# A change to a kernel

A Trainium2 kernel in raw Bass. Each change is traced through the code before it is run; then its result is given, and at the end why.

## The inputs

From the reference program:

~~~python
D_MODEL = 1024
BATCH = 1
SEQ = 2048
DEPTH = 1
CTX_LEN = 256
GRID_W = 64
D_MIX = D_MODEL
HEAD_DIM = 64
D_POOL = D_MIX // 4
D_RWKV = (D_MIX - D_POOL) // 2
D_HGRN = D_MIX - D_POOL - D_RWKV
POOL_WINDOWS = (2, 4, 8, 16)
N_POOL_GROUPS = len(POOL_WINDOWS)
POOL_GROUP = D_POOL // N_POOL_GROUPS
H_RWKV = D_RWKV // HEAD_DIM
H_HGRN = D_HGRN // HEAD_DIM
LORA_W = 64
LORA_A = 64
N_DIR = 2
HGRN_CHUNK = 32
D_RWKV_IN = 3 * D_RWKV + N_DIR * (LORA_W + LORA_A)
D_IN = D_POOL + D_RWKV_IN + 2 * D_HGRN + N_DIR * D_HGRN + D_MIX
ALPHA = float((2 * DEPTH) ** 0.25)
BETA = float((8 * DEPTH) ** -0.25)
LN_EPS = 1e-5
GN_EPS = 64e-5
RMS_EPS = 1e-6
DEPTH_2 = 2
INNER = D_MODEL
A_WIDTH = INNER // 2
B_WIDTH = INNER - A_WIDTH
B_HEADS = B_WIDTH // HEAD_DIM
B_KV_HEADS = B_HEADS // 4
KV_WIDTH = B_KV_HEADS * HEAD_DIM
CONV_WIDTH = 31
Q_BLOCK = 128
ROPE_THETA = 10000.0
C_WIDTH = INNER // 2
C_GROUPS = 4
C_GROUP_DIM = C_WIDTH // C_GROUPS
D_WIDTH = INNER - C_WIDTH
NA_ROWS = 8
def setup_inputs(seed=0):
    out = dict(first_inputs(seed))
    for name, value in second_inputs(seed + 1).items():
        if name != "x":
            out[name + "_2"] = value
    return out
def setup_inputs(seed=0):
    import zlib
    import numpy as np
    out = dict(_drawn_inputs(seed))
    spreads = {}
    factors = {'ctx': 3.826,
     'c_ctx': 3.764,
     'mod_b': 3.835,
     'pool_scale': 4.452,
     'rwkv_w_up': 3.406,
     'rwkv_a0': 8.0,
     'rwkv_gn_g': 7.727,
     'rwkv_gn_b': 8.0,
     'hgrn_norm_g': 7.279,
     'ln_b': 2.872,
     'ctx_2': 4.484,
     'ab_b_ada_2': 8.0,
     'ab_norm_g_2': 8.0,
     'ab_conv_b_2': 8.0,
     'ab_ln_g_2': 8.0,
     'ab_ln_b_2': 8.0,
     'ab_q_norm_g_2': 8.0,
     'ab_k_norm_g_2': 8.0,
     'cd_b_ada_2': 8.0,
     'cd_norm_g_2': 6.981,
     'cd_rpb_2': 8.0}
    for name, (base, spread) in spreads.items():
        noise = np.random.default_rng([zlib.crc32(name.encode()), seed]).standard_normal(out[name].shape)
        drawn = base * np.exp(spread * noise) if base else spread * noise
        out[name] = jnp.asarray(drawn.astype(out[name].dtype))
    for name, factor in factors.items():
        out[name] = (out[name] * factor).astype(out[name].dtype)
    return out
~~~

## The kernel

This version passes the check below. Parts that the changes do not touch are left out, as marked.

~~~python
from contextlib import ExitStack
import numpy as np
import concourse.bass as bass
from concourse import mybir
from concourse.alu_op_type import AluOpType as ALU
F32 = mybir.dt.float32
F32R = mybir.dt.float32r
ACT = mybir.ActivationFunctionType
AX = mybir.AxisListType.X
ds = bass.ds
P = 128
D = 1024
# ... lines 13 to 17 left out
HD = 64
# ... lines 19 to 39 left out
        self.per, self.base, self.n = per, self.done + i * per, 0
# ... lines 41 to 122 left out
    W = 2 * P
# ... lines 124 to 130 left out
    CHUNKS = chunks_lat + [(SEQ, CTX)]
# ... lines 132 to 466 left out
def norm_project(nc, name, x_lat, x_ctx, mod, gain, w, out, groups, ident, eps, later=(), conv=None, rwkv=None):
    NLAT, NCTX = SEQ // P, CTX // P
    TILES = [(x_lat, n, 0, n * P) for n in range(NLAT)] + [(x_ctx, n, 1, SEQ + n * P) for n in range(NCTX)]
    N = len(TILES)
    MC = 384
    PIECES = [(l, c * MC, MC) for l in range(2) for c in range(3 * D // MC)][:12] if later else []
    PIECES += [(2, c, min(MC, 3 * D - c)) for c in range(2 * D, 3 * D, MC)] if later else []
    NX = 3
    HK = KT // 2
    CHUNKS = [(c * NT, NT) for c in range(SEQ // NT)] + [(SEQ, CTX)]
    with ExitStack() as ctx:
# ... lines 478 to 505 left out
        with ExitStack() as ctx1:
# ... lines 507 to 526 left out
            ps = [ctx1.enter_context(nc.psum_tensor(f"{name}n_tr{u}", [P, KT, P], F32)) for u in range(2)]
            if later:
# ... lines 529 to 533 left out
                mp = [ctx1.enter_context(nc.psum_tensor(f"{name}n_mod{u}", [P, NT], F32)) for u in range(2)]
# ... lines 535 to 544 left out
            with nc.Block() as block:
# ... lines 546 to 592 left out
                def _(pe):
                    def piece(q):
# ... lines 595 to 597 left out
                        for x in (2 * q, 2 * q + 1):
# ... lines 599 to 602 left out
                            mm.then_inc(mw_free, 1)
                    def early(j):
# ... lines 605 to 612 left out
                        for k in range(h * KT // SHARES, (h + 1) * KT // SHARES):
                            mm = split_product(nc, e_ps[e][c % 2][:, 0:cnt], [a[:, k, :] for a in w_part[e]],
                                               [a[:, k, t0:t0 + cnt] for a in hT], k == 0, k == KT - 1)
                        if h == SHARES - 1:
                            mm.then_inc(e_full[e], 1)
# ... lines 618 to 637 left out
                def _(act):
# ... lines 639 to 651 left out
                    def load_x(t):
                        src, n, _, _ = TILES[t]
                        act.wait_ge(xn_full, t - NX + 1)
                        act.dma_start(x[t % NX][:], src[n * P:(n + 1) * P, :]).then_inc(x_full[t % NX], 16)
# ... lines 656 to 700 left out
                    if later:
                        early_store((N - LAG - 4) // 4)
                        for c in range((N - LAG - 4 + 3) // 4, PER_TILE):
                            early_out(c)
                            if c == PER_TILE - 1:
                                act.wait_ge(w_full[1], 16)
                                nc.scalar.copy(w_part[0][0][:], w_next).then_inc(w_high, 1)
                            early_store(c)
                        act.wait_ge(e_out[0], 16 * PER_TILE)
                    else:
                        for c in range((N - LAG - 2 + 3) // 4, PER_TILE):
                            early_out(c)
                            if c == PER_TILE - 1:
                                act.wait_ge(w_full[0], 32)
                                nc.scalar.copy(w_part[0][0][:], w_sb[0][:]).then_inc(w_high, 1)
# ... lines 716 to 719 left out
                def _(pool):
# ... lines 721 to 731 left out
                    for t in range(N):
                        to = slice(TILES[t][3], TILES[t][3] + P)
# ... lines 734 to 737 left out
                        split_high(nc.gpsimd, hT[0][:, :, to], hf[t % 2][:]).then_inc(high_ready, 1)
                        pool.wait_ge(high_ready, t + 1)
                        split_low(nc.gpsimd, hT[1][:, :, to], hf[t % 2][:], hT[0][:, :, to]).then_inc(split, 1)
# ... lines 741 to 745 left out
                def _(dve):
# ... lines 747 to 772 left out
                    def biased(q):
                        dve.wait_ge(mw_free, 2 * (q + 1))
                        dve.wait_ge(bias_in[q % 3], (q // 3 + 1) * 16)
                        rows = mo[q % 3][:, 0:PIECES[q][2]]
                        for part in QUARTERS[0:3]:
                            link(nc.vector.tensor_tensor(rows, mp[q % 2][part, 0:PIECES[q][2]], rows, ALU.add))
                        nc.vector.tensor_tensor(rows, mp[q % 2][QUARTERS[3], 0:PIECES[q][2]], rows, ALU.add).then_inc(mo_full, 1)
# ... lines 780 to 786 left out
                    def half(t):
# ... lines 788 to 842 left out
        if conv:
            conv_w, conv_b, conv_out = conv
            K, R, HALF = conv_w.shape[0], conv_w.shape[0] // 2, SEQ // 2
            PARTS = [[(0, HALF, 0, HALF + R, R, 0)], [(HALF, HALF, HALF - R, SEQ, 0, 0), (SEQ, CTX, SEQ, CTX, R, HALF + 2 * R)]]
            SPAN = [HALF, HALF + 2 * R + CTX]
            PADS = [[(0, R)], [(HALF + R, HALF + 3 * R), (HALF + 3 * R + CTX, HALF + 4 * R + CTX)]]
            GROUPS = [(t, half) for t in range(4) for half in range(2)]
# ... lines 850 to 855 left out
            wt, cb = s.sb("wt", [P, 4, K]), s.sb("cb", [P, 4])
# ... lines 857 to 861 left out
        with nc.Block() as block:
            @block.sync
            def _(sp):
                def load_group(i):
                    t, half = GROUPS[i]
# ... lines 867 to 872 left out
                    for _, _, lo, hi, at, base in PARTS[half]:
                        n = hi - lo if base == 0 else hi
                        sp.dma_start(cu[i % 2][:, base + at:base + at + n], out[t * P:(t + 1) * P, lo:lo + n]).then_inc(val_in[i % 2], 16)
                        sp.dma_start(cg[:, base + at:base + at + n], out[(4 + t) * P:(5 + t) * P, lo:lo + n]).then_inc(gate_in, 16)
                def keep_taps(i):
                    t, half = GROUPS[i]
                    sp.wait_ge(tap_done, TAPS[i + 1])
                    for t0, n, _, _, _, base in PARTS[half]:
                        at = base
                        sp.dma_start(conv_out[t * P:(t + 1) * P, t0:t0 + n], cy[i % 2][:, at:at + n]).then_inc(conv_stored[i % 2], 16)
                for n in range(EARLY + 2, M):
# ... lines 884 to 886 left out
                    if conv and n == EARLY + 2:
                        for t in range(4):
                            sp.dma_start(wt[:, t, :], conv_w[:, t * P:(t + 1) * P].rearrange("k p -> p k"), allow_slow_non_contiguous=True).then_inc(taps_in, 16)
# ... lines 890 to 911 left out
            def _(pe):
                for n in range(EARLY, M):
                    pe.wait_ge(w_split, n + 1)
                    for c, (t0, cnt) in chunks(n):
                        if uses(n, c):
                            pe.wait_ge(b_free[c], uses(n, c))
                        for k in range(KT):
                            mm = split_product(nc, ps[c][:, 0:cnt], [a[:, k, :] for a in w_part[n % 2]], [a[:, k, t0:t0 + cnt] for a in hT],
                                               k == 0, k == KT - 1)
                        mm.then_inc(b_full[c], 1)
            def copy_out(eng, copy, n, mine):
                if n >= EARLY + 2:
                    eng.wait_ge(o_out[n % 2], (n - EARLY) // 2 * 16)
                for c, (t0, cnt) in chunks(n):
                    if c in mine:
                        eng.wait_ge(b_full[c], uses(n, c) + 1)
                        copy(o[n % 2][:, t0:t0 + cnt], ps[c][:, 0:cnt]).then_inc(b_free[c], 1)
            @block.vector
            def _(dve):
                def convolve(i):
                    t, half = GROUPS[i]
# ... lines 933 to 948 left out
                    for k in range(K):
                        src, dst = u[:, k:k + SPAN[half]], (cz if k % 2 else y)[:, 0:SPAN[half]]
# ... lines 951 to 955 left out
                        else:
                            dve.wait_ge(tap_done, TAPS[i] + k - 1)
                            x = nc.vector.scalar_tensor_tensor(dst, src, wt[:, t, k:k + 1], dst, ALU.mult, ALU.add)
# ... lines 959 to 963 left out
                    nc.vector.tensor_tensor(y[:, 0:SPAN[half]], y[:, 0:SPAN[half]], cz[:, 0:SPAN[half]], ALU.add).then_inc(tap_done, 1)
# ... lines 965 to 984 left out
            def _(act):
# ... lines 986 to 990 left out
                def cast_weights(n):
# ... lines 992 to 994 left out
                    nc.scalar.copy(w_part[n % 2][0][:], w_sb[n % 2][:]).then_inc(w_high, 1)
# ... lines 996 to 1010 left out
                for n in range(EARLY, 0 if conv else M):
                    copy_out(act, nc.scalar.copy, n, (1, 3))
# ... lines 1013 to 1020 left out
def out_project(nc, name, yT, zT, w, parts, kind, gain, bias):
    a = ALPHA if kind == "ln" else 1.0
    tiles = [(x_in, n, out, token0 + n * P, g) for g, (x_in, _, out, count, token0) in enumerate(parts) for n in range(count)]
    N = len(tiles)
    with ExitStack() as ctx:
# ... lines 1026 to 1050 left out
        rows = [(gate, gate_r[g]) for g, (_, gate, _, _, _) in enumerate(parts)]
        rows += [(gain, gain_r)] * (kind != "plain") + [(bias, bias_r)] * (kind == "ln")
        yv, zv, wv = (v.rearrange("(k p) t -> p k t", p=P) for v in (yT, zT, w))
        eps = 1e-5 if kind == "ln" else 1e-6
        with nc.Block() as block:
            @block.sync
            def _(sp):
                def load_yz(t):
                    cols = slice(tiles[t][3], tiles[t][3] + P)
# ... lines 1060 to 1072 left out
                for row, dst in rows:
# ... lines 1074 to 1083 left out
            def _(act):
# ... lines 1085 to 1088 left out
                for k in range(KT):
                    act.wait_ge(w_full[k], 16)
                    nc.scalar.copy(w_part[0][:, k, :], w_sb[:, k, :]).then_inc(w_high, 1)
# ... lines 1092 to 1105 left out
            def _(pe):
                def products(u, k):
                    for h in range(2):
                        mm = split_product(nc, ps[2 * u + h][:], [a[:, k, :] for a in m_part[u]],
                                           [a[:, k, h * NT:(h + 1) * NT] for a in w_part], k == 0, k == KT - 1)
                    return mm
                for u in range(2):
                    pe.wait_ge(m_split, u + 1)
                    for k in range(KT):
                        if u == 0:
                            pe.wait_ge(w_split, k + 1)
                        mm = products(u, k)
                    mm.then_inc(y_full, 1)
                with pe.Fori(0, N // 2 - 1) as i:
                    for u in range(2):
                        pe.wait_ge(m_split, i * 2 + u + 3)
                        pe.wait_ge(res_ready, i * 2 + u + 1)
                        for k in range(KT):
                            mm = products(u, k)
                        mm.then_inc(y_full, 1)
# ... lines 1126 to 1137 left out
            def _(dve):
# ... lines 1139 to 1144 left out
                def finish(t):
# ... lines 1146 to 1148 left out
                    for h in range(2):
                        c = slice(h * NT, (h + 1) * NT)
# ... lines 1151 to 1185 left out
                dve.wait_ge(rows_in, 16 * len(rows))
# ... lines 1187 to 1191 left out
class Pooling:
    ROWS, W = SEQ // HD, HD
# ... lines 1194 to 1221 left out
    def vector(self, dve):
        link = Chain(dve, self.chain)
        WP = self.W + 2 * POOL_PAD
        inner = slice(POOL_PAD, POOL_PAD + self.W)
        for u in self.u:
            for pad in (slice(0, POOL_PAD), slice(POOL_PAD + self.W, WP)):
                self.nc.vector.memset(u[:, :, pad], 0.0).then_inc(self.zeroed, 1)
        self.nc.vector.memset(self.wd[:], 0.0).then_inc(self.zeroed, 1)
        for t in range(2):
# ... lines 1231 to 1233 left out
            for dst, src, lo, hi, r in ((self.a1, self.u[t], 1, WP, (-1, 0)), (self.a2, self.a1, 2, WP - 1, (-1, 1)),
                                        (self.a4, self.a2, 4, WP - 3, (-2, 2)), (a8, self.a4, 8, WP - 7, (-4, 4)))[0:2 + 2 * t]:
                link(self.nc.vector.tensor_tensor(dst[:, :, lo:hi], src[:, :, lo + r[0]:hi + r[0]], src[:, :, lo + r[1]:hi + r[1]], ALU.add))
            for h, sums in enumerate(((self.a1, self.a2), (self.a4, a8))[t]):
                q = slice(h * HD, (h + 1) * HD)
                link(self.nc.vector.tensor_tensor(self.pooled[t][q], sums[q, :, inner],
                                                  self.cnt[q, t:t + 1, :].broadcast_to([HD, self.ROWS, self.W]), ALU.mult))
# ... lines 1241 to 1270 left out
def rwkv_scan(nc, R, E, masks, levels, eye, ident, YR):
    C = HD
    NG = MT_R
    NU = 2 * NG
    NCX, NLT = CTX // P, SEQ // P
    NS = NCX + NLT
    LV = 6
    NI = NG * (LV - 1)
    X_I, X_AL, X_RH, X_KB, X_V = 0, 1, 2, 3, 5
    K_AL, K_E, K_V, K_M, K_AT, K_S0, K_Z, K_W0 = 0, 1, 3, 5, 9, 10, 11, 12
    K_N = 13
    HEADS = [slice(h * HD, (h + 1) * HD) for h in range(2)]
    CHUNKS = [slice(c * C, (c + 1) * C) for c in range(2)]
    LANES = [(cp, h) for h in range(2) for cp in range(2)]
    FIRST_HALF, SECOND_HALF = 3 * NG, 3 * NG + 1
    FRONTS_AT = 3
    with ExitStack() as ctx:
        s = Scope(nc, ctx, "rsc")
        X = [[s.sb(f"X{b}{u}", [P, 6, P]) for u in range(NU)] for b in range(3)]
        XE = [s.sb(f"XE{b}", [P, 2, P]) for b in range(2)]
        TK = [[s.sb(f"TK{b}{g}", [P, K_N, 2, P]) for g in range(NG)] for b in range(2)]
        W = [[s.sb(f"W{b}{g}", [P, 2, 2, P]) for g in range(NG)] for b in range(2)]
        XA = [s.sb(f"XA{g}", [P, 2, 2, HD]) for g in range(NG)]
        PQ = [s.sb(f"PQ{g}", [P, 2, 2, 2, HD]) for g in range(NG)]
        GY = s.sb("GY", [P, NG, 8, HD])
        Y = [s.sb(f"Y{b}", [P, NG, 4, HD]) for b in range(2)]
        S = [s.sb(f"S{a}", [P, NG, 2, HD]) for a in range(2)]
        mk = s.sb("mk", [P, 2, 6, C])
        lv = s.sb("lv", [P, LV, 2, 2, P])
        ey = s.sb("ey", [P, P])
        idn = s.sb("idn", [P, P])
        e = s.sb("e", [P, NU, 2 * CH])
        inv = [ctx.enter_context(nc.psum_tensor(f"rsc_inv{x}", [P, 2, NT], F32)) for x in range(2)]
        db = ctx.enter_context(nc.psum_tensor("rsc_db", [P, 2, NT], F32))
        gram = ctx.enter_context(nc.psum_tensor("rsc_gram", [P, 2, NT], F32))
        const_in, zeroed = s.sem("const_in"), s.sem("zeroed")
        x_in = [s.sems(f"x_in{b}", NU) for b in range(3)]
        xe_ready, tl_full, tl_done, gram_full, m4_done, start_ready = (
            s.sem(n) for n in ("xe_ready", "tl_full", "tl_done", "gram_full", "m4_done", "start_ready"))
        z_full, z_taken, n_full, n_taken, w_ready = (s.sem(n) for n in ("z_full", "z_taken", "n_full", "n_taken", "w_ready"))
        x12_full, x12_ready, pq_full, pq_ready, gy_full, gy_ready = (
            s.sem(n) for n in ("x12_full", "x12_ready", "pq_full", "pq_ready", "gy_full", "gy_ready"))
        st_full, st_ready, y_full, y_ready, y_out = s.sem("st_full"), s.sem("st_ready"), s.sem("y_full"), s.sem("y_ready"), s.sems("y_out", 2)
        def item(i):
            n, j = divmod(i, NI)
            lev, g = divmod(j, NG)
            return n, lev + 1, g
        def taken(i):
            return i // NI * (NI - NG) + min(i % NI, NI - NG)
        def emitted(n):
            return max(0, n - NCX)
        def front_banks(f):
# ... lines 1323 to 1338 stand in the diff
        with nc.Block() as block:
            @block.sync
            def _(sp):
                def load(n, u):
                    m, d = divmod(u, 2)
                    x, b = X[n % 3][u], n % 3
                    if n < NCX:
# ... lines 1346 to 1357 stand in the diff
                    sp.dma_start(x[:, X_V, :], src[:, 4, :]).then_inc(x_in[b][u], 16)
                for u in range(2):
                    load(0, u)
                for dst, src in ((e, E), (ey, eye), (idn, ident), (mk, masks), (lv, levels)):
                    sp.dma_start(dst[:], src).then_inc(const_in, 16)
                for u in range(2, NU):
                    load(0, u)
                for n in range(1, 3):
                    for u in range(NU):
# ... lines 1367 to 1374 left out
                        sp.wait_ge(y_ready, 2 * emitted(n + 1))
                        for d in range(2):
                            tok = (n - NCX) * P if d == 0 else (NS - 1 - n) * P
                            sp.dma_start(YR[d, :, tok:tok + P].rearrange("(g p) t -> p g t", p=P),
                                         Y[n % 2][:, :, 2 * d:2 * d + 2, :].rearrange("p g c t -> p g (c t)")).then_inc(y_out[n % 2], 16)
                for b in range(2):
                    sp.wait_ge(y_out[b], 32 * len([n for n in range(NCX, NS) if n % 2 == b]))
            @block.gpsimd
            def _(pool):
# ... lines 1384 to 1390 stand in the diff
                    nc.gpsimd.tensor_tensor(x[:, X_I, :].rearrange("p (c t) -> p c t", c=2), ey[:].rearrange("p (c t) -> p c t", c=2),
                                            ends.unsqueeze(2).broadcast_to([P, 2, C]), ALU.mult)
                    nc.gpsimd.tensor_tensor(XE[u % 2][:], x[:, X_KB:X_KB + 2, :], ends.unsqueeze(2).broadcast_to([P, 2, P]), ALU.mult).then_inc(xe_ready, 1)
                def start_of(n, u):
# ... lines 1395 to 1401 stand in the diff
                for n in range(NS):
                    scaled(n, 0)
                    scaled(n, 1)
                    for u in range(NU):
                        start_of(n, u)
                        if u + 2 < NU:
                            scaled(n, u + 2)
            @block.tensor
            def _(pe):
                def mm(out, l, r, start=True, stop=True):
                    return nc.tensor.matmul(out, l, r, start=start, stop=stop)
                def turned(n, u):
                    f = n * NU + u
                    x, to = X[n % 3][u], front_banks(f)
                    pe.wait_ge(xe_ready, f + 1)
                    if f >= NU:
                        pe.wait_ge(m4_done, f)
                    elif f >= 4:
                        pe.wait_ge(m4_done, f - 1)
                    for j, src in enumerate((x[:, X_AL, :], XE[u % 2][:, 0, :], XE[u % 2][:, 1, :], x[:, X_V, :])):
                        t = nc.tensor.transpose(to[:, 0, j * P:(j + 1) * P], src, idn[:])
                    t.then_inc(tl_full, 1)
                def grams(n, u):
                    f = n * NU + u
# ... lines 1426 to 1438 stand in the diff
                    n, lev, g = item(i)
                    tk, wt, d = TK[n % 2][g], W[n % 2][g], inv[i % 2]
                    if lev == 1:
                        pe.wait_ge(start_ready, n * NU + 2 * g + 2)
                        pe.wait_ge(tl_done, n * NU + 2 * g + 2)
                    else:
                        pe.wait_ge(w_ready, i - NG + 1)
                    if i >= 2:
                        if item(i - 2)[1] == LV - 1:
                            pe.wait_ge(w_ready, i - 1)
                        else:
                            pe.wait_ge(n_taken, taken(i - 1))
                    for h in range(2):
# ... lines 1452 to 1463 stand in the diff
                    tk, wt, d = TK[n % 2][g], W[n % 2][g], inv[i % 2]
                    pe.wait_ge(z_taken, i + 1)
                    for h in range(2):
# ... lines 1467 to 1473 stand in the diff
                    pe.wait_ge(w_ready, n * NI + NI - NG + g + 1)
                    if g:
                        pe.wait_ge(gy_ready, n * NG + g)
                    elif n:
                        pe.wait_ge(st_ready, 2 * n)
                        if emitted(n):
                            pe.wait_ge(y_ready, 2 * emitted(n))
# ... lines 1481 to 1488 stand in the diff
                    pe.wait_ge(x12_ready, n * NG + g + 1)
                    for u in range(2):
                        for cp, h in LANES:
                            z = other(CHUNKS[cp])
                            last = mm(db[HEADS[h], cp, u * P:(u + 1) * P], XA[g][z, u, h, :], pair(tk, z, h, u, K_E + cp, K_M + 1 + 2 * cp))
                    last.then_inc(pq_full, 1)
                def gains(n, g):
                    tk = TK[n % 2][g]
                    pe.wait_ge(pq_ready, n * NG + g + 1)
                    for u in range(2):
                        for cp, h in LANES:
                            mm(db[HEADS[h], cp, u * P:u * P + HD], tk[:, K_E + cp, u, HEADS[h]], tk[:, K_V + cp, u, HEADS[h]])
                        for cp, h in LANES:
                            last = mm(db[HEADS[h], cp, u * P + HD:(u + 1) * P], tk[:, K_V + cp, u, HEADS[h]], tk[:, K_M + 1 + 2 * cp, u, HEADS[h]])
                    last.then_inc(gy_full, 1)
                def state(n, x):
# ... lines 1505 to 1510 left out
                    for g in range(NG):
                        for u in range(2):
                            cp = x if u == 0 else 1 - x
                            for q in HEADS:
                                at = g * P + u * HD
                                last = mm(db[q, 0, at:at + HD], PQ[g][q, u, cp, 0, :], S[x][q, g, u, :])
                    last.then_inc(st_full, 1)
# ... lines 1518 to 1521 left out
                    for g in range(NG):
                        for u in range(2):
                            cp = x if u == 0 else 1 - x
                            for q in HEADS:
                                at = g * P + u * HD
                                last = mm(db[q, 1, at:at + HD], S[x][q, g, u, :], PQ[g][q, u, cp, 1, :])
                    last.then_inc(y_full, 1)
# ... lines 1529 to 1550 left out
                            (turned, grams)[part](n + 1, u)
            @block.scalar
            def _(act):
                def turned(n, u):
                    f = n * NU + u
                    act.wait_ge(tl_full, f + 1)
                    tk, to = TK[n % 2][u // 2], front_banks(f)[:, 0, :].rearrange("p (a t) -> p a t", a=4)
                    nc.scalar.copy(tk[:, K_AL:K_V + 1, u % 2, :], to)
                    nc.scalar.copy(tk[CHUNKS[1], K_V + 1, u % 2, :], to[CHUNKS[1], 3, :]).then_inc(tl_done, 1)
                def asked(i):
                    n, lev, g = item(i)
                    act.wait_ge(z_full, i + 1)
                    k = 2 if lev == 1 else 1
                    nc.scalar.copy(TK[n % 2][g][:, K_Z:K_Z + k, :, :].rearrange("p a u t -> p u a t"),
                                   inv[i % 2][:, :, 0:k * P].rearrange("p u (a t) -> p u a t", a=k)).then_inc(z_taken, 1)
                def solved(n, g):
                    act.wait_ge(x12_full, n * NG + g + 1)
                    made = db[:, :, 0:2 * P].rearrange("p u (h a k) -> p u h a k", h=2, a=2)
                    nc.scalar.mul(XA[g][:], made[:, :, :, 0, :], -1.0)
                    for cp, t in enumerate(CHUNKS):
                        z = other(t)
                        last = nc.scalar.mul(TK[n % 2][g][z, K_V + cp, :, :].rearrange("p u (h k) -> p u h k", h=2), made[z, :, :, 1, :], -1.0)
                    last.then_inc(x12_ready, 1)
                def gains(n, g):
                    act.wait_ge(gy_full, n * NG + g + 1)
                    nc.scalar.copy(GY[:, g, :, :].rearrange("p (c x) k -> p c (x k)", c=2), db[:, :, 0:2 * P]).then_inc(gy_ready, 1)
                act.wait_ge(const_in, 16 * 5)
                for u in range(NU):
# ... lines 1579 to 1588 left out
            def _(dve):
                def grams(n, u):
                    f = n * NU + u
                    dve.wait_ge(gram_full, f + 1)
                    dst = TK[n % 2][u // 2][:, K_M:K_M + 6, u % 2, :].rearrange("p a (h t) -> p h a t", h=2)
                    src = front_banks(f)[:, :, 0:6 * C].rearrange("p h (a t) -> p h a t", a=6)
                    nc.vector.tensor_tensor(dst, src, mk[:, u % 2, :, :].unsqueeze(1).broadcast_to([P, 2, 6, C]), ALU.mult).then_inc(m4_done, 1)
                def grown(i):
                    n, lev, g = item(i)
# ... lines 1598 to 1613 stand in the diff
                        src = db[:, :, u * P:(u + 1) * P].rearrange("p c (a t) -> p c a t", a=2)
                        plus = X[n % 3][2 * g + u][:, X_I:X_RH + 1:X_RH - X_I, :].rearrange("p a (c t) -> p c a t", c=2)
                        last = nc.vector.tensor_tensor(PQ[g][:, u, :, :, :], src, plus, ALU.add)
                    last.then_inc(pq_ready, 1)
                def state(n, x):
                    dve.wait_ge(st_full, 2 * n + x + 1)
                    dve.wait_ge(gy_ready, n * NG + NG)
                    sums, ys = (db[:, b, 0:NG * P].rearrange("p (g u k) -> p g u k", g=NG, u=2) for b in range(2))
                    gs = GY[:, :, 0::6, :] if x == 0 else GY[:, :, 4:1:-2, :]
# ... lines 1623 to 1628 left out
                    to = Y[n % 2][:, :, 0::3, :] if x == 0 else Y[n % 2][:, :, 1:3, :]
                    gy = GY[:, :, 1::6, :] if x == 0 else GY[:, :, 5:2:-2, :]
                    nc.vector.tensor_tensor(to, ys, gy, ALU.add).then_inc(y_ready, 1)
# ... lines 1632 to 1645 left out
def hgrn(nc, PT, q0, i0, z0, masks, ident, head_ones, YH):
    LV = 6
# ... lines 1648 to 1653 left out
    NU = NP * CH
    ORDER = ((0, 1), (1, 0))
    LEAD, NK = 3, 5
    PAIRS = LV // 2
    MC = 2 * PAIRS * HD
    REGIONS = (slice(0, HALF), slice(HALF, SEQ), slice(SEQ, T))
    BLOCKS = [T >> (j + 1) for j in range(LV - 1)]
    STARTS = [sum(BLOCKS[:j]) for j in range(LV)]
    with ExitStack() as ctx:
# ... lines 1663 to 1668 left out
        LVL = [s.sb(f"lv{u}", [P, LV, HALF]) for u in range(2)]
        mk, idn = s.sb("mk", [P, 2, MC]), s.sb("idn", [P, P])
        ones = s.sb("ones", [P, P])
        KI = [s.sb(f"KI{u}", [P, 3, P]) for u in range(NK)]
        PR = [s.sb(f"P{u}", [P, 2, MC]) for u in range(2)]
        S = [s.sb(f"S{u}", [P, HD]) for u in range(6)]
        Y = [s.sb(f"Y{u}", [P, HALF]) for u in range(2)]
        sc = [ctx.enter_context(nc.psum_tensor(f"hg_sc{u}", [P, 2, NT], F32)) for u in range(2)]
        yb = ctx.enter_context(nc.psum_tensor("hg_yb", [P, 2, NT], F32))
        tb = [ctx.enter_context(nc.psum_tensor(f"hg_tb{u}", [P, NT], F32)) for u in range(2)]
# ... lines 1679 to 1690 left out
        def region(d, w):
            return REGIONS[w] if w == 2 else slice(runs(d)[w], runs(d)[w] + HALF)
# ... lines 1693 to 1696 left out
        def factors(p, j, r):
# ... lines 1698 to 1700 left out
            return late.broadcast_to([P, n, 2 ** j]), early.broadcast_to([P, n, 2 ** j])
# ... lines 1702 to 1708 left out
        def side(a, j):
            x = (a + j) % 2
            return slice(x * HD, (x + 1) * HD)
        def spot(a, j):
            x = a * PAIRS + j // 2
            return slice(x * HD, (x + 1) * HD)
        with nc.Block() as block:
# ... lines 1716 to 1747 left out
            def _(act):
# ... lines 1749 to 1763 left out
                def level(p, w, j):
# ... lines 1765 to 1775 left out
                    nc.scalar.copy(early, keys).then_inc(k_level[w], 1)
                    act.wait_ge(q_step[w], (LV + 1) * p + j + 1)
                    nc.scalar.copy(late, asks).then_inc(q_level[w], 1)
                def turned(g):
# ... lines 1780 to 1783 left out
                    nc.scalar.copy(KI[g % NK][:].rearrange("p a t -> p (a t)"), tb[g % 2][:, 0:3 * P]).then_inc(t_evac, 1)
                def keep(g):
# ... lines 1786 to 1791 left out
                    nc.scalar.copy(Y[w][:, t:t + P].rearrange("p (a t) -> p a t", a=2), yb[:, :, 0:HD]).then_inc(y_kept, 1)
# ... lines 1793 to 1819 left out
            def _(dve):
# ... lines 1821 to 1859 left out
                def state(g, i):
                    p, n, m, d, c = unit(g)
                    at = 2 * c + ORDER[d][i]
                    dve.wait_ge(sc_prod, g + 1)
                    kv = sc[g % 2][:, ORDER[d][i], MC:MC + HD]
                    new = S[(2 * g + i + 1) % 6]
                    if n == 0 and i == 0:
                        dve.wait_ge(block_step, LV * (p + 1))
                        x = nc.vector.tensor_copy(new[:], kv)
                    else:
                        dve.wait_ge(states, 2 * g + i)
                        x = nc.vector.scalar_tensor_tensor(new[:], S[(2 * g + i) % 6][:], ec[p % 2][:, at:at + 1], kv, ALU.mult, ALU.add)
                    x.then_inc(states, 1)
                def mask(g):
# ... lines 1874 to 1876 left out
                    pattern = mk[:, d:d + 1, :].broadcast_to([P, 2, MC])
# ... lines 1878 to 1886 left out
                def asks_times_keys(p, i):
                    m = PHASES[p][0]
                    t = slice(i * NT, (i + 1) * NT)
# ... lines 1890 to 1895 left out
                def times_v(p, i):
                    m = PHASES[p][0]
                    t = slice(i * NT, (i + 1) * NT)
# ... lines 1899 to 1953 left out
            def _(pe):
                def turn(g):
# ... lines 1956 to 1963 left out
                    for a in range(2):
                        chunk, ra = slice(c * P + a * HD, c * P + (a + 1) * HD), slice(a * HD, (a + 1) * HD)
                        nc.tensor.matmul(tb[g % 2][ra, 0:P], ke[p % 2][:, chunk], idn[:], start=True, stop=True)
                    for a in range(2):
                        chunk = slice(c * P + a * HD, c * P + (a + 1) * HD)
                        for x in range(2):
                            last = nc.tensor.matmul(tb[g % 2][x * HD:(x + 1) * HD, (1 + a) * P:(2 + a) * P], v[m % 2][:, chunk], idn[:], start=True, stop=True)
                    last.then_inc(t_prod, 1)
                def front(g):
# ... lines 1973 to 1977 left out
                    for a in range(2):
                        for h in range(2):
                            ra, rh = slice(a * HD, (a + 1) * HD), slice(h * HD, (h + 1) * HD)
                            last = nc.tensor.matmul(sc[g % 2][rh, a, MC:MC + HD], KI[g % NK][ra, 0, rh], KI[g % NK][ra, 1 + a, rh], start=True, stop=True)
                    if c < NLT:
# ... lines 1983 to 1986 left out
                        for j in range(LV):
                            for h in range(2):
                                for a in range(2):
# ... lines 1990 to 1992 left out
                                    last = nc.tensor.matmul(sc[g % 2][side(a, j), h, spot(a, j)], LVL[w][rh, j, tl], LVL[w][rh, j, tl], start=True, stop=True)
                    last.then_inc(sc_prod, 1)
# ... lines 1995 to 2010 left out
                def back(g):
                    p, n, m, d, c = unit(g)
                    pe.wait_ge(pr_ready, latents(g + 1))
                    for i in range(PAIRS):
                        for a in range(2):
                            for h in range(2):
                                rh = slice(h * HD, (h + 1) * HD)
                                last = nc.tensor.matmul(yb[rh, a, 0:HD], KI[g % NK][:, 1 + a, rh], PR[g % 2][:, h, spot(a, 2 * i)],
                                                        start=False, stop=(i + 1 == PAIRS))
                    last.then_inc(y_prod, 1)
                def same(p, i):
# ... lines 2022 to 2028 left out
                    for h in range(2):
                        rh = slice(h * HD, (h + 1) * HD)
                        last = nc.tensor.matmul(yb[rh, i % 2, :], ones[:, rh], k[p % 2][:, i * NT:(i + 1) * NT], start=True, stop=True)
                    last.then_inc(same_prod, 1)
# ... lines 2033 to 2048 left out
def head_norm(nc, name, items, mean_ones, gather, spread, rope=None, before=None, later=None):
    with ExitStack() as ctx:
        s = Scope(nc, ctx, name)
        WMAX = max(it["w"] for it in items)
        NI, SLOTS, W, NG = len(items), 3, SEQ // 8, 8
# ... lines 2054 to 2066 left out
        inv = [s.sb(f"inv{u}", [P, W]) for u in range(2)]
# ... lines 2068 to 2070 left out
        bank = [banks[0:4], banks[4:8]]
        first = before[0](nc, ctx, *before[1], banks[4:8])
        MC = 384
        PIECES = [c * MC for c in range(4, 3 * D // MC)] if later else []
# ... lines 2075 to 2083 left out
        sums, means, centered, squared, gathered, root, inverse = (
            s.sem(n) for n in ("sums", "means", "centered", "squared", "gathered", "root", "inverse"))
# ... lines 2086 to 2093 left out
        with nc.Block() as block:
            @block.sync
            def _(sp):
# ... lines 2097 to 2105 left out
                for dst, src in ((mo, mean_ones), (ga, gather), (sp_, spread)):
                    sp.dma_start(dst[:], src).then_inc(const_in, 16)
# ... lines 2108 to 2115 left out
                if rope:
                    for dst, src in ((cs[:, 0, :], rope[0]), (cs[:, 1, :], rope[1]), (sw[:], rope[2])):
                        sp.dma_start(dst, src).then_inc(const_in, 16)
# ... lines 2119 to 2147 left out
            def _(dve):
# ... lines 2149 to 2159 left out
                def invert(n):
                    dve.wait_ge(root, n + 1)
                    nc.vector.reciprocal(inv[n % 2][:], inv[n % 2][:]).then_inc(inverse, 1)
# ... lines 2163 to 2212 left out
            def _(pe):
# ... lines 2214 to 2251 left out
                for n in range(NI + 1):
# ... lines 2253 to 2261 left out
                    if 0 <= q < len(PIECES):
                        pe.wait_ge(act_ready, 1)
                        pe.wait_ge(mw_full[q], 32)
                        for k in range(KT):
                            mm = nc.tensor.matmul(mp[q][QUARTERS[k % 4], 0:MC], cond_act[:, k, :], mw[q][:, k, :], start=(k < 4), stop=(k >= KT - 4))
                        mm.then_inc(mod_sum, 1)
            @block.scalar
            def _(act):
# ... lines 2270 to 2274 left out
                for n, it in enumerate(items):
# ... lines 2276 to 2286 left out
                    nc.scalar.activation(inv[n % 2][:], bank[n % 2][0][:, 0:W], ACT.Sqrt, bias=ep[:, n:n + 1]).then_inc(root, 1)
class Conformer:
    CHUNKS = [(c * NT, NT) for c in range(4)] + [(SEQ, CTX)]
# ... lines 2290 to 2294 left out
        self.rows = yT[0:self.NTL * P, :].rearrange("(t p) n -> p t n", p=P)
        self.y = [s.sb(f"y{c}", [P, self.NTL, NT]) for c in range(len(self.CHUNKS))]
        self.sq = [s.sb(f"sq{u}", [P, self.NTL, NT]) for u in range(2)]
        self.inv = [s.sb(f"inv{u}", [P, NT]) for u in range(2)]
# ... lines 2299 to 2303 left out
    def loads(self, sp):
        sp.dma_start(self.mo[:], self.mean_ones).then_inc(self.mean_in, 16)
        for c, (t0, n) in enumerate(self.CHUNKS):
            sp.dma_start(self.y[c][:, :, 0:n], self.rows[:, :, t0:t0 + n]).then_inc(self.y_in[c], 16)
# ... lines 2308 to 2421 left out
def attention(nc, QK, VT, ident, tops, yT, row0):
    NK = T // P
    SC = HD ** -0.5
    BLOCKS = [(kv, pair, c * NT, NT, range(NK)) for kv in range(2) for pair in range(2) for c in range(SEQ // NT)]
# ... lines 2426 to 2429 left out
    TILES = [sum(len(x[4]) for x in BLOCKS[:b]) for b in range(NB + 1)]
# ... lines 2431 to 2441 left out
    NBUF = 5
    HIGH, LOW = (slice(0, HD), slice(HD, P)), (slice(HD, P), slice(0, HD))
# ... lines 2444 to 2462 left out
        idn, one = s.sb("idn", [P, P]), s.sb("one", [P, HD])
# ... lines 2464 to 3335 left out
    lv = np.zeros((P, 2, 7, P), f)
# ... lines 3337 to 3348 left out
        first, last = -small[:, 0].T, -small[:, 0]
# ... lines 3350 to 3355 left out
    inv = f(10000.0) ** (-np.arange(16, dtype=f) / f(16))
# ... lines 3357 to 3397 left out
~~~

## The check

Each version is built for the chip and then run in the instruction-level simulator with its race detector on. The run must end, and the outputs must be finite and agree with the reference within bounds. A version can fail by a data race, a semaphore race, a deadlock, NaN or inf, wrong values, a read of memory that it has not written, or a refusal by the build. The simulator fills memory that was never written with NaN and refuses most reads of bytes that still belong to an earlier tile. The race detector takes semaphore waits and drains, with what follows from them, as order. Queue order serves between TensorE's matmuls and transposes, except in the row-tile case below; on another engine it does not order a compute instruction's write after an earlier compute instruction's read, whatever the distance. It also counts as data races, when nothing orders them, two engines on one PSUM bank and 32-partition quadrant, reads included; two matmuls from different row tiles of one tiling mode into one bank and quadrant; and two Pool instructions in which different Q7 cores both read or both write the same 16 partitions, the cores being counted from each operand's start partition. A wait on an engine's compute instruction covers its earlier compute instructions. Most reads of SBUF or PSUM bytes last written under another tensor's name are refused, padding included.

## Change 1, to the kernel above

~~~diff
--- before.py
+++ after.py
@@ -1323,16 +1323,14 @@
             return (inv[0], inv[1], db, gram, db, gram)[f] if f < NU else gram
         def other(t):
             return slice(C, P) if t.start == 0 else slice(0, C)
-        def rows_of(u, t):
-            return other(t) if u == 0 else t
+        def rows_of(t):
+            return other(t)
         def pair(tk, rows, h, u, a, b, v=0):
             both = tk[rows, :, :, :].rearrange("p a u (h t) -> p (a u h) t", h=2)
             x, y = 4 * a + 2 * u + h, 4 * b + 2 * (1 - u if v else u) + h
             return both[:, x:y + 1:y - x, :]
-        def alpha_rho(x, h, u, cp):
+        def alpha_rho(x, h, cp):
             flat = x[HEADS[h], :, :].rearrange("p a t -> p (a t)")
-            if u % 2:
-                return x[HEADS[h], X_AL:X_RH + 1, CHUNKS[cp]]
             if cp == 0:
                 return flat[:, X_AL * P + C:X_AL * P + 3 * C].rearrange("p (a t) -> p a t", a=2)
             return flat[:, X_AL * P:X_AL * P + 6 * C].rearrange("p (a t) -> p a t", a=2)[:, :, 0:C]
@@ -1346,12 +1344,9 @@
                         src = R[NS - 1 - n if d else NLT + n, m, d]
                     else:
                         src = R[NLT - 1 - (n - NCX) if d else n - NCX, m, d]
-                    if d:
-                        sp.dma_start(x[:, X_AL:X_RH + 1, :], src[:, 0:2, :]).then_inc(x_in[b][u], 16)
-                    else:
-                        sp.dma_start(x[:, X_RH, :], src[:, 1, :]).then_inc(x_in[b][u], 16)
-                        for t in CHUNKS:
-                            sp.dma_start(x[:, X_AL, other(t)], src[:, 0, t]).then_inc(x_in[b][u], 16)
+                    sp.dma_start(x[:, X_RH, :], src[:, 1, :]).then_inc(x_in[b][u], 16)
+                    for t in CHUNKS:
+                        sp.dma_start(x[:, X_AL, other(t)], src[:, 0, t]).then_inc(x_in[b][u], 16)
                     keys = x[:, X_KB:X_KB + 2, :].rearrange("p a (c t) -> p (a c) t", c=2)
                     sp.dma_start(keys[:, 1:3, :], src[:, 2, :].rearrange("p (c t) -> p c t", c=2)).then_inc(x_in[b][u], 16)
                     sp.dma_start(keys[:, 0:4:3, :], src[:, 3, :].rearrange("p (c t) -> p c t", c=2)).then_inc(x_in[b][u], 16)
@@ -1384,7 +1379,7 @@
                 def scaled(n, u):
                     f = n * NU + u
                     x = X[n % 3][u]
-                    pool.wait_ge(x_in[n % 3][u], (n // 3 + 1) * (96 if u % 2 == 0 else 64))
+                    pool.wait_ge(x_in[n % 3][u], (n // 3 + 1) * 96)
                     if f >= 2:
                         pool.wait_ge(tl_full, f - 1)
                     ends = e[:, u, 2 * n:2 * n + 2]
@@ -1395,7 +1390,7 @@
                     g, d = u // 2, u % 2
                     pool.wait_ge(m4_done, n * NU + u + 1)
                     tk = TK[n % 2][g]
-                    nc.gpsimd.tensor_tensor(W[n % 2][g][:, d, :, :], tk[:, K_S0:K_AT - 1:-1, d, :], ey[:].unsqueeze(1).broadcast_to([P, 2, P]),
+                    nc.gpsimd.tensor_tensor(W[n % 2][g][:, :, d, :], tk[:, K_S0:K_AT - 1:-1, d, :], ey[:].unsqueeze(1).broadcast_to([P, 2, P]),
                                             ALU.add).then_inc(start_ready, 1)
                 nc.gpsimd.memset(S[0][:], 0.0).then_inc(zeroed, 1)
                 pool.wait_ge(const_in, 16 * 5)
@@ -1426,13 +1421,14 @@
                     x, to = X[n % 3][u], front_banks(f)
                     pe.wait_ge(tl_done, f + 1)
                     for cp in range(2):
-                        for h in range(2):
-                            mm(to[:, h, cp * P:(cp + 1) * P], x[HEADS[h], X_KB + cp, :], alpha_rho(x, h, u, cp))
+                        for half in CHUNKS:
+                            for h in range(2):
+                                mm(to[half, h, cp * P:(cp + 1) * P], x[HEADS[h], X_KB + cp, half], alpha_rho(x, h, cp))
                     for cp, h in LANES:
                         be = slice(C, P) if cp == 0 else slice(0, C)
-                        mm(to[other(CHUNKS[cp]), h, 4 * C:5 * C], x[HEADS[h], X_AL, rows_of(u % 2, CHUNKS[cp])], x[HEADS[h], X_KB + cp, be])
+                        mm(to[other(CHUNKS[cp]), h, 4 * C:5 * C], x[HEADS[h], X_AL, rows_of(CHUNKS[cp])], x[HEADS[h], X_KB + cp, be])
                     for cp, h in LANES:
-                        be, al = slice(C, P) if cp == 0 else slice(0, C), rows_of(u % 2, CHUNKS[cp])
+                        be, al = slice(C, P) if cp == 0 else slice(0, C), rows_of(CHUNKS[cp])
                         last = mm(to[al, h, 5 * C:6 * C], x[HEADS[h], X_KB + cp, be], x[HEADS[h], X_AL, al])
                     last.then_inc(gram_full, 1)
                 def asked(i):
@@ -1452,12 +1448,12 @@
                         for u in range(2):
                             for cp, t in enumerate(CHUNKS):
                                 z = other(t)
-                                last = mm(d[rows_of(u, t), u, HEADS[h]], tk[z, K_M + 2 * cp, u, HEADS[h]], wt[z, u, 1, HEADS[h]])
+                                last = mm(d[rows_of(t), u, HEADS[h]], tk[z, K_M + 2 * cp, u, HEADS[h]], wt[z, 1, u, HEADS[h]])
                     if lev == 1:
                         for h in range(2):
                             for u in range(2):
                                 for cp, t in enumerate(CHUNKS):
-                                    last = mm(d[rows_of(u, t), 1 - u, P + h * HD:P + (h + 1) * HD], tk[t, K_M + 2 * cp, u, HEADS[h]], tk[t, K_V + cp, u, HEADS[h]])
+                                    last = mm(d[rows_of(t), 1 - u, P + h * HD:P + (h + 1) * HD], tk[t, K_M + 2 * cp, u, HEADS[h]], tk[t, K_V + cp, u, HEADS[h]])
                     last.then_inc(z_full, 1)
                 def grown(i):
                     n, lev, g = item(i)
@@ -1467,7 +1463,7 @@
                         for u in range(2):
                             for z in CHUNKS:
                                 at = u * P + h * HD
-                                last = mm(d[z, 0, at:at + HD], tk[z, K_Z, u, HEADS[h]], wt[z, u, 0, HEADS[h]])
+                                last = mm(d[z, 0, at:at + HD], tk[z, K_Z, u, HEADS[h]], wt[z, 0, u, HEADS[h]])
                     last.then_inc(n_full, 1)
                 def solved(n, g):
                     tk, wt = TK[n % 2][g], W[n % 2][g]
@@ -1481,8 +1477,8 @@
                     for h in range(2):
                         for u in range(2):
                             for t in CHUNKS:
-                                z = rows_of(u, t)
-                                last = mm(db[other(t), u, h * P:(h + 1) * P], wt[z, u, 0, HEADS[h]], pair(tk, z, h, u, K_AL, K_W0, 1))
+                                z = rows_of(t)
+                                last = mm(db[other(t), u, h * P:(h + 1) * P], wt[z, 0, u, HEADS[h]], pair(tk, z, h, u, K_AL, K_W0, 1))
                     last.then_inc(x12_full, 1)
                 def moves(n, g):
                     tk = TK[n % 2][g]
@@ -1598,16 +1594,13 @@
                     dve.wait_ge(n_full, i + 1)
                     wt = W[n % 2][g]
                     new = inv[i % 2][:, 0, 0:2 * P].rearrange("p (u t) -> p u t", u=2)
-                    made = nc.vector.copy_predicated(wt[:, :, 0, :], lv[:, lev, :, 0, :].bitcast(mybir.dt.uint32), new)
+                    made = nc.vector.copy_predicated(wt[:, 0, :, :], lv[:, lev, :, 0, :].bitcast(mybir.dt.uint32), new)
                     if lev == LV - 1:
                         made.then_inc(w_ready, 1)
                         return
                     made.then_inc(n_taken, 1)
                     dve.wait_ge(n_taken, taken(i + 1))
-                    nc.vector.transpose(wt[:, 0, 1, :], wt[:, 0, 0, :])
-                    for t in CHUNKS:
-                        last = nc.vector.transpose(wt[other(t), 1, 1, :], wt[t, 1, 0, :])
-                    last.then_inc(w_ready, 1)
+                    nc.vector.transpose(wt[:, 1, :, :].rearrange("p u t -> p (u t)"), wt[:, 0, :, :].rearrange("p u t -> p (u t)")).then_inc(w_ready, 1)
                 def moves(n, g):
                     dve.wait_ge(pq_full, n * NG + g + 1)
                     for u in range(2):
~~~

### Trace

**Step 1. Hunks in order.**
- `rows_of(t)` loses `u` and always gives `other(t)`. `alpha_rho(x, h, cp)` loses the branch for odd `u`.
- `load`: both directions now load `X_RH` once and `X_AL` as two swapped chunks on `x_in[b][u]`.
- `scaled`: the wait is `(n // 3 + 1) * 96` for every `u`.
- `start_of`: W goes from [P, u, v, P] to [P, v, u, P], and `W[...][:, :, d, :]` is written.
- `grams`: the M=128 products are split in two halves of 64, and the A products use the new `rows_of`.
- `asked`: output rows `rows_of(t)` in the banks of `inv[i % 2]`, with `wt[z, 1, u, ...]`.
- `grown`, `solved`: the new index order of W; in `solved`, `z = other(t)` for both `u`.
- DVE `grown`: `copy_predicated` on `wt[:, 0, :, :]`, and one transpose [P, 256] replaces three.

**Step 2. DMA counts.** Each (n, u) now issues 1 (`X_RH`) + 2 (`X_AL` chunks) + 2 (`keys`) + 1 (`X_V`) = 6 transfers, which makes 96. Trip n=0 waits for 96, n=3 for 192. The wait asks for the full total of all transfers issued to that buffer, so no partial count can satisfy it. Closed by `(n // 3 + 1) * 96`.

**Step 3. Does `alpha_rho` pick the right columns for odd u?** X_AL=1, X_RH=2. With `x[:, X_AL, other(t)] <- src[:, 0, t]`, chunk 0 of alpha sits at AL[64:128] and chunk 1 at AL[0:64]. For cp=0, flat columns 192..319 are AL[64:128] then RH[0:64], both chunk 0. For cp=1, 128..511 viewed as 2 × 192 and cut to 64 gives AL[0:64] and RH[64:128], both chunk 1. Values agree.

**Step 4. `grams`: row tiles against banks.** `to[half, h, cp * P:(cp + 1) * P]` has K rows `HEADS[h]`, so bank h is fed by row tile h alone, in either half. The A products also take `x[HEADS[h], ...]` into bank h. Output rows for slots 4 and 5 are `other(CHUNKS[cp])`, and cp 0 and 1 together cover all 128 partitions, so DVE's read of columns 0:6C meets only written bytes. The earlier transposes into `to[:, 0, ...]` are behind `tl_done`. Each (bank, quadrant) has a single row tile. Closed. The contents of `masks` for odd u come from lines left out.

**Step 5. W layout.** `start_of` writes slots 10 then 9 (K_S0, K_AT) into v = 0, 1 for direction d: shape [P, 2, P] on both sides. Readers use `wt[z, 1, u, ...]` in `asked` and `wt[z, 0, u, ...]` in `grown` and `solved`. DVE writes `wt[:, 0, :, :]` from `new`, [P, 2, P], and the mask has the same shape. All users follow the new order.

**Step 6. Is a single [128, 256] transpose equivalent?** The Trainium skill says in "VectorE: DVE Perf Modes" that the DVE transposes 32×32 blocks independently. `wt[:, 1, :, :]` flattens to 256 contiguous columns, giving a 4 × 8 grid of blocks kept in place. The last level returns before any transpose, so only levels 1 to 4 pass here; with doubling from 2 the nonzero blocks reach 32 at level 4. The old cross-partition moves for u=1 were needed because its two copies sat in opposite halves; now `rows_of(t)` puts both in `other(t)`. The preceding write is covered by `dve.wait_ge(n_taken, taken(i + 1))`. PE reads of v=1 come before `n_full`, which DVE has awaited. No fault here.

**Step 7. `asked`: which row tile writes which bank and half?** Take i=0, n=0, lev=1, g=0, with d = `inv[0]`, a tensor of [P, 2, 512] fp32. One index of its second axis is 2 KiB, which is one bank.

First set: `d[rows_of(t), u, HEADS[h]]` from `tk[z, ...]` and `wt[z, 1, u, ...]`, z = `other(t)`.
- u=0, cp=0: K rows 64:128, output partitions 64:128, bank 0.
- u=0, cp=1: K rows 0:64, output 0:64, bank 0.
- u=1, cp=0: K rows 64:128, output 64:128, bank 1.
- u=1, cp=1: K rows 0:64, output 0:64, bank 1.

So both banks are now fed straight: half z from row tile z.

Second set, at lev 1: `d[rows_of(t), 1 - u, P + h * HD:...]` from `tk[t, K_M + 2 * cp, ...]` and `tk[t, K_V + cp, ...]`.
- u=0, cp=0: K rows 0:64, output 64:128, bank 1.
- u=0, cp=1: K rows 64:128, output 0:64, bank 1.
- u=1, cp=0: K rows 0:64, output 64:128, bank 0.
- u=1, cp=1: K rows 64:128, output 0:64, bank 0.

These are crossed in both banks. Bank 0, partitions 64:128, is written by the row tile at 64 (first set, u=0, cp=0) and by the row tile at 0 (second set, u=1, cp=0). Both have K=64 and M=64, hence one tiling mode.

**Step 8. Was it so before the change?** With the old `rows_of(1, t) = t`, the first set for u=1 was crossed in bank 1 and the second set for u=1 was straight in bank 0. Bank 0 was therefore straight throughout and bank 1 crossed throughout. The index `1 - u` kept each (bank, half) on one row tile. The new `rows_of(t)` removes that pairing while `1 - u` stays.

**Step 9. Does anything order the two sets?** Between them stands only `if lev == 1:`. The single increment is `last.then_inc(z_full, 1)` after the second set, and no PE wait separates them. Disjoint columns (0:128 against 128:256) do not help, since "PSUM — Partial Sum Buffer" in the Trainium skill keeps different row tiles out of one bank at one time and leaves the synchronisation to software; its measured case raised the collision error. The check states that queue order does not serve across row tiles of one tiling mode in one bank and quadrant. The matmuls are 64 columns wide and up to eight stand in the set, all without a wait, so the detector sees an unordered pair. This recurs for every level-1 item.

**Step 10. Remaining places.** `grown` writes `d[z, 0, ...]` from row tile z after `z_taken` reaches i+1, which orders it behind both sets. `solved` now has output `other(t)` and K rows `other(t)` in both banks: straight, one row tile per half. `pair(..., 1)` still fetches the `1 - u` slot where W0 was stored, on rows `other(t)` that now hold it. Values look consistent.

**Step 11. Weighing.** The arithmetic, counts and layouts hold, and no wait loses its increment. The fault is the pair of row tiles in one bank and half of `inv`, certain from the first level-1 item because no wait parts them. The forecast is a PSUM data race at `asked(0)`.

Verdict before the run: it fails with a data race (chance of passing: 5 in 100).

### Result

The version failed with a data race.

~~~text
PsumBankConflict: PSUM bank conflict (core 0): PE WRITE(rsc_inv0) and the earlier PE WRITE(rsc_inv0) both use PSUM bank 1, partitions 64-95, and nothing orders them: the earlier instruction is PE instruction #4230 and engine PE is only synchronized with PE instructions through #4191. PSUM collision: two Tensor Engine matmuls from different row tiles (stationary operands at SBUF partitions 64 and 0, tiling mode 64x64) write the same PSUM bank quadrant (partitions 64-127 and 64-127) without ordering. The PE array runs different row tiles of one tiling mode concurrently; on trn2 this is NRT error 1004 (PSUM_COLLISION) at 4 or more fp32 columns per matmul and silently wrong sums at 1-2 columns.
Prior Instruction I-11146 :  PE Matmult out=[dt.float32@rsc_inv0_set+66112:[[1024, 64], [1, 64]]] in=[dt.float32@rsc_W00_set+33216:[[512, 64], [1, 64]], dt.float32@rsc_TK00_set+214464:[[3328, 64], [1, 64]]] start_tensor_calc=True stop_tensor_calc=True tile_size=(64, 64) tile_position=(64, 64) 
Current Instruction I-11148 :  PE Matmult out=[dt.float32@rsc_inv0_set+66176:[[1024, 64], [1, 64]]] in=[dt.float32@rsc_TK00_set+768:[[3328, 64], [1, 64]], dt.float32@rsc_TK00_set+1280:[[3328, 64], [1, 64]]] start_tensor_calc=True stop_tensor_calc=True tile_size=(64, 64) tile_position=(0, 64) 
~~~

## Trying a fix

Step 7 found it: bank 1 of `rsc_inv0`. I-11146 is its u=1, cp=0 product from row tile 64, I-11148 the second set's u=0, cp=0 product from row tile 0. The sets can take separate banks; a wait would keep both in one.

~~~diff
--- before.py
+++ after.py
@@ -1449,10 +1449,10 @@
                             for cp, t in enumerate(CHUNKS):
                                 z = other(t)
-                                last = mm(d[rows_of(t), u, HEADS[h]], tk[z, K_M + 2 * cp, u, HEADS[h]], wt[z, 1, u, HEADS[h]])
+                                last = mm(d[rows_of(t), 0, u * P + h * HD:u * P + (h + 1) * HD], tk[z, K_M + 2 * cp, u, HEADS[h]], wt[z, 1, u, HEADS[h]])
                     if lev == 1:
                         for h in range(2):
                             for u in range(2):
                                 for cp, t in enumerate(CHUNKS):
-                                    last = mm(d[rows_of(t), 1 - u, P + h * HD:P + (h + 1) * HD], tk[t, K_M + 2 * cp, u, HEADS[h]], tk[t, K_V + cp, u, HEADS[h]])
+                                    last = mm(d[rows_of(t), 1, (1 - u) * P + h * HD:(1 - u) * P + (h + 1) * HD], tk[t, K_M + 2 * cp, u, HEADS[h]], tk[t, K_V + cp, u, HEADS[h]])
                     last.then_inc(z_full, 1)
                 def grown(i):
@@ -1558,6 +1558,6 @@
                     act.wait_ge(z_full, i + 1)
                     k = 2 if lev == 1 else 1
-                    nc.scalar.copy(TK[n % 2][g][:, K_Z:K_Z + k, :, :].rearrange("p a u t -> p u a t"),
-                                   inv[i % 2][:, :, 0:k * P].rearrange("p u (a t) -> p u a t", a=k)).then_inc(z_taken, 1)
+                    nc.scalar.copy(TK[n % 2][g][:, K_Z:K_Z + k, :, :],
+                                   inv[i % 2][:, 0:k, 0:2 * P].rearrange("p a (u t) -> p a u t", u=2)).then_inc(z_taken, 1)
                 def solved(n, g):
                     act.wait_ge(x12_full, n * NG + g + 1)
~~~

Bank 0 now takes only straight products and bank 1 only crossed ones, so each half of a bank has one row tile. The evacuation reads bank a into slot `K_Z + a`, and column block 1 - u keeps the order that `solved` fetches. `grown` reuses bank 0, straight, after `z_taken`. Semaphore counts and space stay. The remaining risk is wrong values: the masks for odd u, in left-out lines, may likely depend on the old placement. Chance of passing: 87 in 100.

The patched version passed the check.

The run confirms separate banks for the two sets and settles the guess about the odd-`u` masks for these inputs; the patched version was not run on a chip. The patch cures the fault, adds no wait and gives up no part of the change. The forecast's "Bank 0 now takes only straight products" holds for `asked` and `grown`: in the first trip `grams` also sends row tile 0 into both halves of bank 0 and row tile 64 into both halves of bank 1, ordered earlier through `start_ready`.

## Why change 1 failed

Two matmuls from different row tiles of one tiling mode may not write one PSUM bank and quadrant without ordering. The check states this, and so does the Trainium skill in "PSUM — Partial Sum Buffer". Disjoint columns do not help.

Before the change, `rows_of(1, t) = t` protected the bank index `1 - u`: bank 0 was fed only straight and bank 1 only crossed by the two sets.

The fault is real on a chip. The PSUM page measures error 1004 for two row tiles of one mode in one bank and quadrant at 4 or more fp32 columns; these have 64.

The trace in hindsight. Steps 7 to 9 decided it: the bank and row-tile table, the old straight and crossed pairing, and the absence of a wait. The recount agrees with them: each set has 8 matmuls. Step 7 spelled out the bank 0 pair; the message names a bank 1 pair, which its table also contains.

Step 4 left the odd-`u` masks to lines not printed, and step 6 stated the block growth although the level masks are not printed either. The patched version keeps the loads, the split `grams` and the single transpose, so its pass settles those doubts for the simulator and these inputs.

To carry over. When a change alters which output half a row tile writes, list the row tile, bank and half of every matmul that no wait orders against it, and check that any bank index paired with the old rule, here `1 - u`, changed with it.
